# A change to a kernel

A Trainium2 kernel in raw Bass. Each change is traced through the code before it is run; then its result is given, and at the end why.

## The inputs

From the reference program:

~~~python
D_MODEL = 1024
BATCH = 1
SEQ = 512
DEPTH = 2
CHUNK = 64
HEAD_DIM = 64
N_HEADS_A = 8
N_IDX_HEADS = 8
D_IDX = 64
TOPK_MAX = 256
Q_BLOCK = 128
N_HEADS_B = 8
N_PAST_CHUNKS = 8
BAND = (N_PAST_CHUNKS + 1) * CHUNK
REL_LO = -(CHUNK - 1)
REL_HI = 256
N_REL = REL_HI - REL_LO + 1
ROT_DIM = HEAD_DIM // 4
ROPE_THETA = 500000.0
D_FF = -(-8 * D_MODEL // (3 * 256)) * 256
EPS = 1e-6
W_A = N_HEADS_A * HEAD_DIM
W_B = N_HEADS_B * HEAD_DIM
INDEX_SCALE = (D_IDX ** -0.5) * (N_IDX_HEADS ** -0.5)
IN_SIZES = (W_A, HEAD_DIM, HEAD_DIM, N_IDX_HEADS * D_IDX, D_IDX, N_IDX_HEADS,
            W_B, W_B, W_B, D_MODEL, D_MODEL)
D_IN = sum(IN_SIZES)
DEPTH_2 = 1
QBLK = 128
ATT_HEADS = 16
ATT_HEAD_DIM = 64
ATT_WIDTH = ATT_HEADS * ATT_HEAD_DIM
POOL_WINDOWS = (2, 4, 8, 16)
POOL_GROUPS = len(POOL_WINDOWS)
POOL_WIDTH = D_MODEL
POOL_GROUP_DIM = POOL_WIDTH // POOL_GROUPS
SSM_EXPAND = 2
SSM_INNER = SSM_EXPAND * D_MODEL
SSM_HEAD_DIM = 64
SSM_GROUPS = 4
SSM_STATE = 128
def setup_inputs(seed=0):
    out = dict(first_inputs(seed))
    for name, value in second_inputs(seed + 1).items():
        if name != "x":
            out[name + "_2"] = value
    return out
def setup_inputs(seed=0):
    import zlib
    import numpy as np
    out = dict(_drawn_inputs(seed))
    spreads = {}
    factors = {'g_mix': 8.0,
     'b_in': 5.912,
     'qn_a': 8.0,
     'kn_a': 8.0,
     'qn_b': 8.0,
     'kn_b': 8.0,
     'rel_bias': 8.0,
     'g_ffn': 6.229,
     'b_forget_2': 56.264,
     'pool_scale_2': 38.312,
     'conv_b_2': 58.595,
     'd_skip_2': 64.0,
     'ssm_norm_w_2': 39.888,
     'b_ada_2': 4.354,
     'ln_ffn_b_2': 2.848,
     'b_router_2': 3.211,
     'w_attn_o_2': 8.0,
     'dt_bias_2': 6.555,
     'a_log_2': 7.026}
    for name, (base, spread) in spreads.items():
        noise = np.random.default_rng([zlib.crc32(name.encode()), seed]).standard_normal(out[name].shape)
        drawn = base * np.exp(spread * noise) if base else spread * noise
        out[name] = jnp.asarray(drawn.astype(out[name].dtype))
    for name, factor in factors.items():
        out[name] = (out[name] * factor).astype(out[name].dtype)
    return out
~~~

## The kernel

This version passes the check below. Parts that the changes do not touch are left out, as marked.

~~~python
import numpy as np
import concourse.bass as bass
from concourse import mybir
from contextlib import ExitStack, contextmanager
F32 = mybir.dt.float32
F32R = mybir.dt.float32r
I32 = mybir.dt.int32
ALU = mybir.AluOpType
ACT = mybir.ActivationFunctionType
AX = mybir.AxisListType
ds = bass.ds
P = 128
D, SEQ, KC = 1024, 512, 8
QT = SEQ // P
# ... lines 15 to 30 left out
    at, out = 0, {}
# ... lines 32 to 39 left out
VEC2, NV2 = column_map([("b_ada", 48), ("pool_scale", 8), ("ln_mix_g", 8), ("ln_mix_b", 8), ("ln_ffn_g", 8),
                        ("ln_ffn_b", 8), ("b_forget", 1), ("dt_bias", 1), ("a_log", 1), ("ssm", 4 * SP_N),
# ... lines 42 to 47 left out
        self.stages, self.inc, self.base, at = stages, {}, {}, dict(start or {})
# ... lines 49 to 54 left out
    def at(self, stage, counter, turn=0, layer=0):
        value = self.base[stage].get(counter, 0) + turn * self.inc[stage].get(counter, 0)
        return layer * self.total.get(counter, 0) + value
# ... lines 58 to 73 left out
LAYER = Plan([
    ("norm1", 1, dict(aux=1)),
# ... lines 76 to 89 left out
    ("ssd", 4, dict(unit=10, lin=10, aux=1)),
    ("ssdout", 8, dict(unit=3, lin=2)),
    ("out", 8, dict(unit=1, lin=1)),
    ("router", 1, dict(aux=5)),
], {k: LAYERS * n for k, n in LAYER.total.items()})
def pool_lin(g, what):
    at = SECOND.at("pool", "lin")
    if what in ("u0", "u1"):
        return at + (int(what[1]) if g == 0 else 6 * g - 3 + int(what[1]))
    return at + 2 + 6 * g + {"gate0": 0, "pool0": 3, "gate1": 4, "pool1": 5}[what] - (2 if g == 3 and what != "gate0" else 0)
def pool_unit(g, what):
    at = SECOND.at("pool", "unit")
    if what in ("u0", "u1"):
# ... lines 103 to 109 stand in the diff
EARLY, EARLY2 = 8, 16
class Stream:
    def __init__(self):
        self.offset, self.units, self.ada = 0, [], []
        self.beside, self.turn, self.last_tile, self.tiles_in = [], 0, [0] * 4, [0] * 4
        self.landed = [0] * SLOTS
        self.n_split = 0
        self.build()
    def slot(self, size):
        at = self.offset
        self.offset += size * P
        return at, size
    def tiles(self, n, early=0):
# ... lines 123 to 140 left out
    def build(self):
# ... lines 142 to 144 left out
        for layer in range(LAYERS):
            p = lambda stage, turn, n=0: LAYER.at(stage, "lin", turn, layer) + n
# ... lines 147 to 236 left out
        self.eng, self.sem, self.n = eng, sem, 0
# ... lines 238 to 254 left out
def two_blocks(nc, w_all, vec1_all, vec2_all, consts, x_in, pos_in, cond, rel, out):
    ctx = ExitStack()
    with ctx:
        sems = {}
        def sem(name):
            if name not in sems:
                sems[name] = ctx.enter_context(nc.semaphore(name))
            return sems[name]
# ... lines 263 to 280 left out
        rstd = sb("rstd", SEQ)
# ... lines 282 to 321 left out
        csil, wada, mod_next, mod_sum = part(D), part(2 * D), part(16), part(16)[:, 0:4]
# ... lines 323 to 379 left out
        x_tok = h.rearrange("p a b -> p (a b)").rearrange("p (a b) -> p a b", b=D)
# ... lines 381 to 404 left out
        position, cum, unit, chosenT = (abuf[:, n, :] for n in (10, 11, 12, 13))
# ... lines 406 to 412 left out
        lin, aux = [banks[:, 0, :], banks[:, 1, :]], banks[:, 2, :]
# ... lines 414 to 420 left out
        def v2(name, i=0, n=1):
            at = VEC2[name][0] + i
            return vec2[:, at:at + n]
# ... lines 424 to 436 left out
        def read(eng, a):
            eng.wait_ge(aux_free, a + 1)
# ... lines 439 to 455 left out
        def _(sp):
            units, ada, beside = iter(enumerate(STREAM.units)), iter(enumerate(STREAM.ada)), iter(STREAM.beside)
            def load(turns=1):
                for _ in range(turns):
                    n, (_, copies, _, _, _) = next(units)
                    if n >= BESIDE_RING:
                        produced(sp, SECOND.at("out", "lin") - 1)
                        sp.wait_ge(w_in[n % SLOTS], STREAM.units[n - SLOTS][3])
                    elif n >= SLOTS:
                        end = STREAM.units[n - SLOTS][0]
                        if isinstance(end, tuple):
                            sp.wait_ge(sem("piece_done"), end[1])
                        else:
                            produced(sp, end)
                    for (at, size), to, width, to_pitch, a, pitch, span, skip in copies:
                        src = w_all[at:at + size * P].rearrange("(p n) -> p n", p=P)[:, a:a + span]
                        if span == width:
                            dst = raw_at(n)[:, to:to + width]
                        else:
                            count = span // pitch
                            src = src.rearrange("p (a b) -> p a b", b=pitch)[:, :, skip:skip + width]
                            dst = raw_w[n % SLOTS][:, 0:count * to_pitch]\
                                .rearrange("p (a b) -> p a b", b=to_pitch)[:, :, to:to + width]
                        sp.dma_start(dst, src).then_inc(w_in[n % SLOTS], 16)
            def load_tile():
                (at, size), i, buf, last, _ = next(beside)
                if last:
# ... lines 483 to 493 stand in the diff
                    sp.dma_start(ada_first[:, 4 * i * D:4 * (i + 1) * D], src).then_inc(sem("wada_in%d" % i), 16)
            load(1)
            for layer in range(LAYERS):
                load(MIX.index("ga1") - 1)
                load_tile()
                load(2)
                for i in range(1, EARLY):
                    load_tile()
                    if i < 7:
                        load()
                sp.wait_ge(sem("masked"), LAYER.at("mix", "step", 0, layer) + 4 * QT)
                load_tile()
                sp.wait_ge(sem("normed"), layer * 5 + 5)
                load_tile()
                sp.wait_ge(o_free, LAYER.at("mix", "o", 1, layer))
                load_tile()
                load_tile()
                for t in range(8):
                    load()
# ... lines 513 to 515 left out
                    load()
                    if t < 6:
                        load_tile()
                load(8)
                for t in range(FF_T):
                    load(2)
                    if t < 16:
                        load_tile()
                load(24)
            load(7)
            for j in range(8):
                load()
                load_tile()
                load()
                load_tile()
                load()
            load(2)
            sp.wait_ge(sem("masked"), SECOND.at("att", "step", 8))
            load_tile()
            sp.wait_ge(sem("vt_done"), 8)
            load_tile()
            sp.wait_ge(o_free, SECOND.at("att", "o", 8))
            load_tile()
            load_tile()
            for t in range(8):
                load()
# ... lines 542 to 544 left out
            load(20 + 40 + 24 + 8 - 3)
            def expert(b):
                return sp.value_load(expert_of[0:1, ds(b, 1)], min_val=0, max_val=E_N - 1)
            def part_of(e, n):
                return w_all[ds(e * EXPERT + (STREAM.experts + n * (EXPERT // 3)), EXPERT // 3)].rearrange("(p n) -> p n", p=P)
            def gate_and_up(b, first=False):
                e = expert(b)
                for u in range(4):
                    if not first:
                        sp.wait_ge(sem("unit_used"), 4 * b + (u - 3))
                    half = u % 2
                    sp.dma_start(slot_raw[u], part_of(e, u // 2)[:, half * (SLOT // 2):(half + 1) * (SLOT // 2)])\
                        .then_inc(w_in[u], 16)
            def down_in(b, par, freed=None):
                e = expert(b)
                if freed is not None:
                    sp.wait_ge(sem("d_done"), freed)
                sp.dma_start(down[par], part_of(e, 2)).then_inc(sem("wd_in%d" % par), 16)
            for p in range(2):
                produced(sp, SECOND.end["lin"] - 2 + p)
            router_told(sp, "experts_known")
            sp.wait_ge(sem("htok_done"), 2 * QT)
            gate_and_up(0, True)
            down_in(0, 0)
            gate_and_up(1)
            gate_and_up(2)
            down_in(1, 1)
            with sp.Fori(0, (N_BLK - 3) // 2) as i:
                for n in range(2):
                    b = 2 * i + (n + 3)
                    gate_and_up(b)
                    down_in(b - 1, n, b - 1)
            down_in(N_BLK - 1, 0, N_BLK - 1)
            for t in range(QT):
                sp.wait_ge(sem("y_done"), 2 * t + 2)
                sp.dma_start(out[:, :, t * P:(t + 1) * P], x[:, :, t * P:(t + 1) * P]).then_inc(out_done, 16)
            sp.wait_ge(out_done, 16 * QT)
        @block.tensor
        def _(pe):
            pe.sem_inc(sem("d_done"), 1)
            def bank_for(p):
                if p >= 2:
                    taken(pe, p - 2)
                return lin[p % 2]
            def aux_for(a):
                if a:
                    read(pe, a - 1)
            def keep_going(n):
                for _ in range(n):
                    pe.matmul(ob, ones, cst[:, 0:SEQ], start=True, stop=True)
            def passes(bank, u, a, m, chunk, first, last):
# ... lines 596 to 692 left out
            for layer in range(LAYERS):
                at = lambda stage, counter, turn=0: LAYER.at(stage, counter, turn, layer)
                if layer == 0:
                    pe.wait_ge(sem("cst_in"), 16)
                    for k in range(KC):
                        column_sum(0, lambda k: h[:, k, :], k,
                                   lambda k: pe.wait_ge(sem("x_squared"), k + 1))
# ... lines 700 to 743 left out
                keep_going(6 if layer else 12)
# ... lines 745 to 875 left out
                two_sums(at("norm2", "aux"), h[:, 6, :], h[:, 7, :], 12 * layer + 6,
                         lambda: pe.wait_ge(sem("x_squared"), (layer + 1) * (2 * KC)))
                keep_going(6)
# ... lines 879 to 892 left out
                if layer + 1 < LAYERS:
                    two_sums(LAYER.at("norm1", "aux", 0, layer + 1), squares[:, 6, :], squares[:, 7, :], 12 * layer + 12,
                             lambda: pe.wait_ge(sem("x_squared"), (layer + 1) * (2 * KC) + KC))
# ... lines 896 to 904 left out
            keep_going(6)
# ... lines 906 to 975 left out
            for g in range(4):
# ... lines 977 to 979 left out
                if g == 3:
                    keep_going(6)
# ... lines 982 to 1059 left out
            for t in range(8):
# ... lines 1061 to 1064 left out
                if t == 0:
                    spread_row(v2("ln_mix_g", 0, KC), sc_b)
                    spread_row(v2("ln_mix_b", 0, KC), pt_b)
# ... lines 1068 to 1073 left out
            def out_chunks(n, ks, merged_ready=False):
                (t, c), p = OUT[n], at("out", "lin", n)
                bank, tokens = lin[p % 2], slice(t * P, (t + 1) * P)
                if ks[0] == 0:
                    bank_for(p)
                for k in ks:
                    u = at("out", "unit", 4 * c + k // 2)
                    if merged_ready:
                        pe.wait_ge(sem("m_split"), LAYERS * KC + k + 1)
                    pe.wait_ge(w_lower, STREAM.units[u][4])
                    cols = slice(k % 2 * SEQ, (k % 2 + 1) * SEQ)
                    upper, lower = hi_at(u)[:, cols], lo_at(u)[:, cols]
                    pe.matmul(bank, mg2_hi[:, k, tokens], upper, start=(k == 0), stop=False)
                    pe.matmul(bank, mg2_hi[:, k, tokens], lower, start=False, stop=False)
                    mm = pe.matmul(bank, mg2_lo[:, k, tokens], upper, start=False, stop=(k == KC - 1))
                if ks[-1] == KC - 1:
                    mm.then_inc(lin_full[p % 2], 1)
# ... lines 1091 to 1107 left out
            def logits(t):
# ... lines 1109 to 1111 left out
                for k in range(KC):
                    mm = pe.matmul(aux[:, t * E_N:(t + 1) * E_N], hT[:, k, t * P:(t + 1) * P], v2("w_router", k * E_N, E_N),
                                   start=(k == 0), stop=(k == KC - 1))
                if t == QT - 1:
                    mm.then_inc(aux_full, 1)
            def turn_token_normal(t):
                turn_normal(t, normal[t % 2], (sem("x_scaled"), 8) if t < 2 else (sem("hT_done"), 2 * t - 2))
            out_chunks(0, range(0, 6), True)
            out_chunks(1, range(0, 6))
            out_chunks(0, range(6, KC), True)
            out_chunks(1, range(6, KC))
            pe.wait_ge(sem("x_back"), 16 * LAYERS + 16)
            pe.wait_ge(sem("rows_kept"), 3)
            turn_x(0)
            turn_x(1)
            out_chunks(2, range(KC))
            turn_x(2)
# ... lines 1129 to 1144 stand in the diff
            for t in range(QT):
                for half in range(2):
                    n = 2 * t + half
                    if n >= 4:
                        pe.wait_ge(sem("htok_done"), n - 3)
                    bank = (sc_b, pt_b)[half][t % 2]
                    for k in range(4):
                        mm = pe.transpose(bank[:, k * P:(k + 1) * P], hT[:, 4 * half + k, t * P:(t + 1) * P], ident)
                    mm.then_inc(sem("ht_done"), 1)
            for n in range(2):
                taken(pe, SECOND.end["lin"] - 2 + n)
            spread_row(mod[:, 40:48], lin)
            router_told(pe, "chosen")
# ... lines 1158 to 1229 left out
                turn_hidden(b)
            with pe.Fori(0, (N_BLK - 3) // 2) as i:
                for n in range(2):
                    b = 2 * i + (n + 3)
                    gate_or_up(b, 0)
                    gate_or_up(b, 1)
                    rows_in(b + 1, n)
                    down_block(b - 1, n)
                    turn_hidden(b)
            down_block(N_BLK - 1, 0)
            keep_going(12)
            for t in range(QT):
                if t == 0:
# ... lines 1243 to 1248 stand in the diff
        def pieces_of(n_units=len(STREAM.units)):
            state = [0]
            def up_to(last, take):
                while state[0] <= min(last, n_units - 1):
                    u = state[0]
                    state[0] += 1
                    if not STREAM.units[u][2]:
                        take(u, u % SLOTS, filled(u))
            return up_to
        @block.scalar
        def _(act):
            mine = Steps(act, sem("act_steps"))
            act.dma_start(csil, cond[:, 0:D]).then_inc(sem("cond_in"), 16)
            act.dma_start(cst[:, :], consts).then_inc(sem("cst_in"), 16)
            act.dma_start(x[:, :, :], x_in).then_inc(sem("x_in"), 16)
            act.dma_start(pts[1].bitcast(I32), pos_in).then_inc(boot, 16)
            act.dma_start(vec[:, :], vec1_all[0:P * NV1].rearrange("(p n) -> p n", p=P)).then_inc(vec_in, 16)
            act.dma_start(vec2[:, :], vec2_all).then_inc(sem("vec2_in"), 16)
            def load_vectors(layer):
                src = vec1_all[ds(layer * (P * NV1), P * NV1)].rearrange("(p n) -> p n", p=P)
                if layer:
                    act.dma_start(vec[:, :], src).then_inc(vec_in, 16)
                act.wait_ge(vec_in, layer * 32 + 16)
# ... lines 1272 to 1288 stand in the diff
                act.preload_act_table_set("natural_log_exp_and_others")
            def root(scale, eps, a):
                summed(act, a)
                act.activation(rstd[:, :], aux, ACT.Sqrt, scale=scale, bias=eps).then_inc(aux_free, 1)
            def rough_inverse_root(a):
                summed(act, a)
                act.activation(rstd[:, :], aux, ACT.Identity, scale=1.0 / HD, bias=EPS)
                act.activation(rs[:, :], aux, ACT.Ln, scale=1.0 / HD, bias=EPS).then_inc(aux_free, 1)
                read(act, a)
                act.activation(rs[:, :], rs[:, :], ACT.Exp, scale=-0.5).then_inc(sem("rs_done"), 1)
            def affine(dst, scaled, scale, shift, signal, upper=None):
                for k in range(KC):
# ... lines 1301 to 1307 left out
            v2_at = lambda name: (lambda k: v2(name, k))
# ... lines 1309 to 1336 left out
                    taken(act, after)
                act.activation(sg[n][:, :], lin[p % 2], func, bias=bias).then_inc(lin_free[p % 2], 1)
            def upper_merged(done_at, dst, src, t):
                act.wait_ge(sem("merged_done"), done_at + t + 1)
                act.activation(dst[:, t, :], src[:, t, :], ACT.Copy).then_inc(sem("m_upper"), 1)
            for layer in range(LAYERS):
                at = lambda stage, counter, turn=0: LAYER.at(stage, counter, turn, layer)
                if layer:
                    act.wait_ge(sem("x_out"), 128)
                root(1.0 / D, EPS, at("norm1", "aux"))
                if layer == 0:
                    act.wait_ge(sem("vec2_in"), 16)
# ... lines 1349 to 1355 stand in the diff
                affine(h, layer * 2 * KC, gain_at(0), mod_at(0), sem("h_upper"), hx_hi)
                if layer == 0:
                    upper_to(2)
                    act.wait_ge(sem("mod_summed"), 1)
                act.dma_start(relb, rel[ds(layer * (P * 8 * SEQ), P * 8 * SEQ)]
                              .rearrange("(p a b) -> p a b", p=P, a=8)).then_inc(rel_in, 16)
                log_and_exp()
                act.wait_ge(vec_in, layer * 32 + 32)
                st = at("mix", "step")
                def take(name):
                    n = MIX.index(name)
                    bias = "va" if name == "vw" else name[:2]
# ... lines 1368 to 1370 left out
                    upper_to(at("mix", "unit") + n + 3)
                def square(name):
# ... lines 1373 to 1375 left out
                    act.activation(sq[:, :], src, ACT.Square).then_inc(sem("sq_done"), 1)
                def keep_gate(t):
# ... lines 1378 to 1381 left out
                    upper_to(at("mix", "unit") + n + 3)
# ... lines 1383 to 1454 left out
                for t in range(8):
# ... lines 1456 to 1459 left out
                    upper_to(u + 3)
# ... lines 1461 to 1466 left out
                    if t == 7:
                        act.dma_start(x[:, :, :], x_kept if layer else x_in).then_inc(sem("x_back"), 16)
                    upper_to(u + 4)
                upper_merged(layer * KC, mg_hi, merged, 7)
                for t in range(8):
                    taken(act, at("out", "lin", t))
                    act.activation(h[:, t, :], x[:, t, :], ACT.Square).then_inc(sem("x_squared"), 1)
                    upper_to(at("out", "unit", t) + 3)
                    if t == 1:
                        act.wait_ge(sem("mod_summed"), layer + 2)
                        act.dma_start(csil, cond[:, ds(layer * D + D, D)]).then_inc(sem("c_in"), 16)
                        if layer + 1 < LAYERS:
                            load_vectors(layer + 1)
                    elif t == 3:
                        act.wait_ge(sem("c_in"), layer * 16 + 16)
                        act.activation(csil, csil, ACT.Silu).then_inc(sem("c_ready"), 1)
# ... lines 1483 to 1489 left out
                for t in range(FF_T):
                    p, u = at("gu", "lin", t), at("gu", "unit", t)
                    gate(p, t % 2, ACT.Silu, after=p - 3 if t >= 2 else None)
                    upper_to(u + 3)
                    if t in range(1, 5):
                        upper_hidden(t - 1)
                    upper_to(u + 4)
# ... lines 1497 to 1499 left out
                for t in range(8):
                    upper_to(at("down", "unit", t) + 4)
                    if t:
                        taken(act, at("down", "lin", t - 1))
                        keep(t - 1)
                        if layer + 1 < LAYERS:
                            act.activation(squares[:, t - 1, :], x[:, t - 1, :], ACT.Square).then_inc(sem("x_squared"), 1)
                    if t == 4:
                        square_roots()
                    upper_to(at("down", "unit", t) + 5)
                taken(act, at("down", "lin", 7))
                keep(7)
                if layer + 1 < LAYERS:
                    act.activation(squares[:, 7, :], x[:, 7, :], ACT.Square).then_inc(sem("x_squared"), 1)
            at = lambda stage, counter, turn=0: SECOND.at(stage, counter, turn)
            SC0 = 2 * LAYERS * KC
            def layer_norm(stage, n, dst, scale, shift, signal, upper=None):
                for k in range(KC):
                    act.wait_ge(sem("centred"), n * KC + k + 1)
                    act.activation(merged2[:, k, :], dst[:, k, :], ACT.Square).then_inc(sem("centred_squared"), 1)
                root(1.0 / D, LN_EPS, at(stage, "aux") + 1)
                affine(dst, SC0 + n * KC, scale, shift, signal, upper)
            upper_to(at("fd", "unit") + 2)
# ... lines 1523 to 1525 left out
            act.activation(gain[0:32, 0:1], v2("a_log")[0:32], ACT.Exp).then_inc(sem("fd_act"), 1)
            act.wait_ge(sem("f_bias"), 16)
            produced(act, p)
            act.activation(raw[0][0:48, :], lin[p % 2][0:48, :], ACT.Identity, bias=v2("dt_bias")[0:48])\
                .then_inc(lin_free[p % 2], 1)
            upper_to(at("fd", "unit") + 3)
# ... lines 1532 to 1545 left out
            def take(n):
# ... lines 1547 to 1554 left out
                upper_to(at("att", "unit") + n + 3)
            def keep_att_gate(t):
# ... lines 1557 to 1559 left out
                upper_to(at("attgate", "unit", t) + 3)
# ... lines 1561 to 1582 left out
            for t in range(8):
# ... lines 1584 to 1588 left out
                upper_to(u + 3)
            def pool_inputs(g):
                for t in range(2):
# ... lines 1592 to 1595 left out
                    upper_to(pool_unit(g, "u%d" % t) + 3)
            def pool_gate(g, t):
                gate(pool_lin(g, "gate%d" % t), t, ACT.Sigmoid,
                     after=pool_lin(g - 1, "pool%d" % t) if g else at("attout", "lin", 6 + t))
                upper_to(pool_unit(g, "gate%d" % t) + (3 if t == 0 else 2))
# ... lines 1601 to 1628 left out
            for i in range(4):
                p, u = at("ssd", "lin", i), at("ssd", "unit", i)
                def conv_out(t):
                    taken(act, p + t)
                    dst = xsT[:, t, :] if t < 4 else (bmT, cmT)[t - 4]
                    act.activation(dst, cv[t % 2], ACT.Silu, bias=v2("ssm", i * SP_N + 5 * t + 4))\
                        .then_inc(sem("silu_done"), 1)
                for t in range(6):
                    produced(act, p + t)
                    upper_to(u + t + 3)
# ... lines 1639 to 1643 left out
                def gate_z(t):
                    if i * 4 + t >= 2:
                        act.wait_ge(sem("yz_done"), i * 4 + t - 1)
                    gate(p + 6 + t, t % 2, ACT.Silu)
                    upper_to(u + t + 9)
                def squared(t):
                    act.wait_ge(sem("yz_done"), i * 4 + t + 1)
                    act.activation(y_squared[t], yg[:, t, :], ACT.Square).then_inc(sem("yg_squared"), 1)
# ... lines 1652 to 1668 left out
            for t in range(8):
# ... lines 1670 to 1686 left out
                upper_to(u + 4)
# ... lines 1688 to 1692 left out
                upper_to(u + 5)
            upper_merged(LAYERS * KC, mg2_hi, merged2, 7)
            square_roots()
            upper_to(at("out", "unit") + 3)
            def scale_x(t):
                for half in range(2):
                    act.wait_ge(sem("x_turned"), 2 * t + half + 1)
                    act.activation(x_tok[:, t, half * SEQ:(half + 1) * SEQ], (sc_b, pt_b)[t % 2][half], ACT.Copy, scale=ALPHA)\
                        .then_inc(sem("x_scaled"), 1)
            def deviation(t, i):
                act.wait_ge(sem("spread_known"), i + 1)
                m = moments[:, t, 12:16]
                act.activation(m[:, 2:3], m[:, 1:2], ACT.Sqrt, scale=1.0, bias=LN_EPS).then_inc(sem("deviation"), 1)
            def normalise(t, i, dst):
# ... lines 1707 to 1714 stand in the diff
                normalise(t, t, normal[t % 2])
            def turned_half(i, half, scale, shift, signal):
                t = i % QT
                act.wait_ge(sem("normal_turned"), 2 * i + half + 1)
                for k in range(4):
                    n = 4 * half + k
                    ins = act.activation(hT[:, n, t * P:(t + 1) * P], (sc_b, pt_b)[half][t % 2][:, k * P:(k + 1) * P],
                                         ACT.Identity, scale=scale(n), bias=shift(n))
                ins.then_inc(signal, 1)
# ... lines 1724 to 1741 stand in the diff
            act.activation(rt[0], rt[0], ACT.Exp).then_inc(sem("probs_exp"), 1)
            for t in range(QT):
                for half in range(2):
                    act.wait_ge(sem("ht_done"), 2 * t + half + 1)
                    act.activation(htok[:, t, half * SEQ:(half + 1) * SEQ], (sc_b, pt_b)[half][t % 2], ACT.Copy)\
                        .then_inc(sem("htok_done"), 1)
            keep_row(3, made_row, lin)
            def upper_rows(b):
                act.wait_ge(sem("rows_turned"), b + 1)
                for half in range(2):
                    act.activation(xT_hi[:, half * SEQ:(half + 1) * SEQ], pt_b[half], ACT.Copy).then_inc(sem("xTa_done"), 1)
            def upper_weights(b, units):
                for u in units:
# ... lines 1755 to 1758 left out
            def gate_half(b):
                act.wait_ge(sem("unit_used"), 4 * b + 2)
                act.activation(sg[0][:, :], lin[0], ACT.Silu).then_inc(sem("silu_read"), 1)
# ... lines 1762 to 1772 left out
                upper_weights(b + 1, (2, 3))
            for b in (1, 2):
                step(b)
            with act.Fori(1, (N_BLK - 1) // 2 - 1) as i:
                for n in range(2):
                    step(2 * i + (n + 1))
            step(N_BLK - 2)
            act.wait_ge(sem("hidden"), N_BLK - 1)
            gate_half(N_BLK - 1)
            upper_rows(N_BLK)
            square_roots()
            def y_made(t, halves=2):
                for half in range(halves):
# ... lines 1786 to 1794 stand in the diff
            mine = Steps(dve, sem("dve_steps"))
            tell = mine.tell
            TT, TS, STT = dve.tensor_tensor, dve.tensor_scalar, dve.scalar_tensor_tensor
            MUL, ADD, SUB, MAX, MIN = ALU.mult, ALU.add, ALU.subtract, ALU.max, ALU.min
            for name in ("prep_done", "xd_done"):
                dve.sem_inc(sem(name), 2)
            dve.sem_inc(sem("ub_free"), 4)
            dve.sem_inc(sem("yd2_done"), 1)
            def modulate(weights, k0, tiles, signal, bias=None):
                for n in range(tiles):
                    w = weights[:, n * D:(n + 1) * D]
                    mine(dve.tensor_tensor_reduce(w, w, csil, 1.0, 0.0, MUL, ADD, mod_sum[:, n:n + 1]))
# ... lines 1807 to 1813 left out
            def modulate_beside(k, bias=None):
# ... lines 1815 to 1821 left out
                mine(dve.tensor_tensor_reduce(w, w, csil, 1.0, start, MUL, ADD, dst))
# ... lines 1823 to 1833 left out
            def scaled_tiles(dst, src, a, lower=None, inverted=False):
                if not inverted:
                    read(dve, a)
                    mine(dve.reciprocal(rstd[:, :], rstd[:, :]))
                for k in range(KC):
                    TT(dst[:, k, :], src[:, k, :], rstd[:, :], MUL).then_inc(sem("scaled"), 1)
# ... lines 1840 to 1844 left out
            def layer_norm(stage, n, dst, lower=None):
# ... lines 1846 to 1848 left out
                read(dve, a)
# ... lines 1850 to 1853 left out
            def rotate(a, src, dst):
# ... lines 1855 to 1857 left out
                read(dve, a)
                tell(TT(dst, dst, tmp[:, :], ADD), sem("prep_done"))
            def take_transposed(a, dst, src):
                summed(dve, a)
                dve.tensor_copy(dst, src).then_inc(aux_free, 1)
                read(dve, a)
# ... lines 1864 to 1874 left out
            def sums_inverted(step, s):
                n = 2 * (s % QT)
                dve.wait_ge(sem("exp_done"), step + 1)
                return dve.reciprocal(rcp[:, n:n + 2], esum[:, n:n + 2])
# ... lines 1879 to 1891 left out
            def angles():
                TWO_PI = 2 * np.pi
                c1 = 6.28125
                c2 = float(np.float32(np.round((TWO_PI - c1) * 2 ** 20) / 2 ** 20))
                c3 = float(TWO_PI - c1 - c2)
                MAGIC = 1.5 * 2 ** 23
                ang, turns = sm[0], sm[1]
                dve.wait_ge(boot, 16)
                dve.wait_ge(sem("cst_in"), 16)
                mine(dve.tensor_copy(ang, pts[1].bitcast(I32)))
                mine(TS(ang, ang, col("inv_freq"), None, MUL))
                mine(TS(turns, ang, 1 / TWO_PI, MAGIC, MUL, ADD))
                mine(TS(turns, turns, MAGIC, None, SUB))
                for c in (c1, c2, c3):
                    mine(STT(ang, turns, -c, ang, MUL, ADD))
                PI = 3.1415925
                TS(tmp[:, :], ang, PI, -PI, MIN, MAX).then_inc(sem("angle_done"), 1)
            def turns_made():
                dve.wait_ge(sem("sin_done"), 1)
                mine(TT(cosT[:, :], cosT[:, :], cosT[:, :], MUL))
                mine(TS(cosT[:, :], cosT[:, :], -2.0, 1.0, MUL, ADD))
            dve.wait_ge(sem("c_ready"), 1)
            hold(dve)
# ... lines 1915 to 1928 stand in the diff
                mine(TT(mod[:, 0:16], mod_next, v1("b_ada", 0, 16), ADD))
                gains(0, 8, v1("g_mix", 0, 8))
                scaled_tiles(h, x, at("norm1", "aux"), lower_h(hx_hi, layer * 2 * KC), layer == 0)
                dve.wait_ge(vec_in, layer * 32 + 32)
                st = at("mix", "step")
                for name in ("qn_b", "qn_a"):
                    mine(TS(v1(name), v1(name), HD ** -0.5, None, MUL))
                def lin_of(name):
                    return at("mix", "lin") + MIX.index(name)
                def raw_of(name):
                    return raw[(at("mix", "prep") + PREPARED.index(name)) % 2]
                def sums(name):
                    return at("mix", "aux") + SUMS.index(name)
                def head_normed(name, dst, g, signal):
                    dve.wait_ge(sem("rs_done"), layer * len(NORMED) + NORMED.index(name) + 1)
                    mine(TT(tmp[:, :], rs[:, :], rs[:, :], MUL))
                    mine(STT(tmp[:, :], rstd[:, :], -0.5, tmp[:, :], MUL, MUL))
# ... lines 1946 to 1973 left out
                read(dve, sums("t_vw"))
# ... lines 1975 to 2083 left out
                for t in range(8):
                    residual(at("out", "lin", t), t, mod[:, 16 + t:17 + t])
                    if t >= 2:
                        dve.wait_ge(sem("x_squared"), layer * (2 * KC) + KC + t)
                        added(h[:, t - 1, :], h[:, t - 2, :], h[:, t - 1, :], 12 * layer + t - 1)
                scaled_tiles(h, x, at("norm2", "aux"), lower_h(hf_hi, (layer * 2 + 1) * KC))
                dve.wait_ge(sem("c_ready"), layer + 2)
# ... lines 2091 to 2103 left out
                for t in range(8):
                    residual(at("down", "lin", t), t, mod[:, 40 + t:41 + t])
                    if t >= 2 and layer + 1 < LAYERS:
                        dve.wait_ge(sem("x_squared"), (layer + 1) * (2 * KC) + t)
# ... lines 2108 to 2113 left out
            mine(TT(mod[:, 0:16], mod_next, v2("b_ada", 0, 16), ADD))
# ... lines 2115 to 2135 left out
            read(dve, a + 1)
# ... lines 2137 to 2139 left out
            read(dve, a + 2)
# ... lines 2141 to 2147 left out
            def turn_values(j):
# ... lines 2149 to 2151 left out
                read(dve, a)
# ... lines 2153 to 2159 left out
            for s in range(STEPS):
# ... lines 2161 to 2169 left out
                if r % 2:
                    modulate_beside(16 + s // 2, v2)
# ... lines 2172 to 2186 left out
            for t in range(8):
                if t == 0:
                    values_of(7)
                for k in range(16 + EARLY2 + 2 * t, 18 + EARLY2 + 2 * t):
                    modulate_beside(k, v2)
# ... lines 2192 to 2213 left out
            def pool_gated(g, t):
# ... lines 2215 to 2217 left out
                mine(STT(lin[q % 2], lin[q % 2], v2("pool_scale", k), sg[t][:, :], MUL, MUL))
# ... lines 2219 to 2231 left out
            def group_root(i):
                read(dve, at("ssd", "aux", i))
                mine(dve.reciprocal(aux, rstd[:, :]))
            def group_norm(i, tiles):
                for t in tiles:
                    mine(STT(yT[:, i * 4 + t, :], yg[:, t, :], v2("ssm", i * SP_N + 34 + t), aux, MUL, MUL))
                if 3 in tiles:
                    dve.sem_inc(sem("yT_done"), 1)
            for i in range(4):
                p = at("ssd", "lin", i)
                gpar = lambda n: v2("ssm", i * SP_N + n)
# ... lines 2243 to 2324 left out
            def mixed(n):
                (t, c), p = OUT[n], at("out", "lin", n)
                cols = slice(c * SEQ, (c + 1) * SEQ)
                produced(dve, p)
                TT(sg[n % 2], lin[p % 2], gate_row[:, cols], MUL).then_inc(lin_free[p % 2], 1)
                taken(dve, p)
                dve.wait_ge(sem("x_scaled"), 2 * t + c + 1)
                mine(TT(x_tok[:, t, cols], x_tok[:, t, cols], sg[n % 2], ADD))
                mine(dve.bn_stats(stats(t, c), x_tok[:, t, cols]))
            def moments_known(t):
                tell(dve.bn_aggr(moments[:, t, 12:14], moments[:, t, 0:12]), sem("spread_known"))
            def inverted(t, i):
                dve.wait_ge(sem("deviation"), i + 1)
                mine(dve.reciprocal(root_of(t), root_of(t)))
            def shifted(t, i):
                inverted(t, i)
                tell(STT(shift_of(t), mean(t), -1.0, root_of(t), MUL, MUL), sem("shift_known"))
            def token_norms(t):
                moments_known(t)
                mine(STT(x_tok[:, t, :], x_tok[:, t, :], mean(t), g_row, SUB, MUL))
                inverted(t, 2 * t)
                mine(STT(x_tok[:, t, :], x_tok[:, t, :], root_of(t), b_row, MUL, ADD))
                for c in range(2):
                    mine(dve.bn_stats(stats(t, c), x_tok[:, t, c * SEQ:(c + 1) * SEQ]))
# ... lines 2349 to 2361 stand in the diff
            mixed(7)
            token_norms(3)
            def turned_half(i, scale, shift, signal):
                t = i % QT
                dve.wait_ge(sem("normal_turned"), 2 * i + 2)
                for k in range(4):
                    ins = TS(hT[:, 4 + k, t * P:(t + 1) * P], pt_b[t % 2][:, k * P:(k + 1) * P], scale(4 + k), shift(4 + k), MUL, ADD)
                tell(ins, signal)
            turned_half(QT - 1, lambda k: gain[:, 8 + k:9 + k], lambda k: mod[:, 24 + k:25 + k], sem("hT_done"))
            mine(dve.memset(unit, 1.0))
            mine(dve.tensor_tensor_scan(iota, unit[:, 0:P], unit[:, 0:P], -1.0, MUL, ADD))
            rep = lambda v: v.unsqueeze(2).broadcast_to([P, QT, E_N])
# ... lines 2374 to 2378 left out
            read(dve, a + 0)
# ... lines 2380 to 2385 left out
            step(dve.reciprocal(s4[1], s4[0]))
            step(TT(probs, probs, rep(s4[1]), MUL))
            step(TT(sel, probs, v2("b_router", 0, E_N).unsqueeze(1).broadcast_to([P, QT, E_N]), ADD))
# ... lines 2389 to 2426 left out
            read(dve, a + 1)
# ... lines 2428 to 2432 left out
            read(dve, a + 2)
# ... lines 2434 to 2439 left out
            read(dve, a + 3)
# ... lines 2441 to 2443 left out
            read(dve, a + 4)
# ... lines 2445 to 2457 left out
            step(dve.reciprocal(s4[1], s4[0]))
# ... lines 2459 to 2461 left out
            for t in range(QT):
                mine(TS(x_tok[:, t, :], x_tok[:, t, :], ALPHA, None, MUL))
# ... lines 2464 to 2513 left out
            made_half(N_BLK - 1, 0)
            second = merged2.rearrange("p a b -> p (a b)").rearrange("p (a b) -> p a b", b=D)
            def combine(t):
                dve.wait_ge(sem("gathered%d" % t), 16)
                mine(STT(x_tok[:, t, :], htok[:, t, :], weight1[:, t:t + 1], x_tok[:, t, :], MUL, ADD))
                if t:
                    shifted(t - 1, 2 * QT + t - 1)
                dve.wait_ge(sem("paired%d" % t), 16)
                mine(STT(x_tok[:, t, :], second[:, t, :], weight2[:, t:t + 1], x_tok[:, t, :], MUL, ADD))
                for c in range(2):
                    mine(dve.bn_stats(stats(t, c), x_tok[:, t, c * SEQ:(c + 1) * SEQ]))
                moments_known(t)
# ... lines 2526 to 2531 stand in the diff
            up_to = pieces_of()
            def lower(u, s, n):
                pool.wait_ge(w_upper, STREAM.units[u][4])
                pool.tensor_tensor(lo_at(u)[:, 0:n], raw_at(u)[:, 0:n], hi_at(u)[:, 0:n], ALU.subtract)\
                    .then_inc(w_lower, 1)
            def lower_to(u):
                up_to(u, lower)
            def normalised(step, s):
                p, w, n = pb[s % 3], P * (s % QT + 1), 2 * (s % QT)
                pool.wait_ge(sem("rcp_done"), step % STEPS + step // STEPS * (4 * QT) + 1)
                pool.tensor_tensor(p[:, :, 0:w], p[:, :, 0:w], rcp[:, n:n + 2].unsqueeze(2).broadcast_to([P, 2, w]),
                                   ALU.mult).then_inc(sem("pn_pool"), 1)
            for layer in range(LAYERS):
                at = lambda stage, counter, turn=0: LAYER.at(stage, counter, turn, layer)
# ... lines 2546 to 2669 left out
def kernel(**inputs):
# ... lines 2671 to 2701 left out
        for name, at, n in (("qa", QA, 4), ("qi", QI, 4), ("qb", QB, 4), ("kb", KB, 4), ("vb", VB, 4), ("ga", GA, 8),
                            ("gb", GB, 8)):
# ... lines 2704 to 2711 left out
        at = np.clip(np.arange(P)[:, None] - np.arange(SEQ)[None] + SEQ - P, -63, 256) + 63
# ... lines 2713 to 2735 left out
    for name in ("pool_scale", "ln_mix_g", "ln_mix_b", "ln_ffn_g", "ln_ffn_b"):
# ... lines 2737 to 2750 left out
    arrays = {
# ... lines 2752 to 2755 left out
        "x_in": np.ascontiguousarray(g["x"][0].T.reshape(KC, P, SEQ).transpose(1, 0, 2)),
# ... lines 2757 to 2767 left out
~~~

## The check

Each version is built for the chip and then run in the instruction-level simulator with its race detector on. The run must end, and the outputs must be finite and agree with the reference within bounds. A version can fail by a data race, a semaphore race, a deadlock, NaN or inf, wrong values, a read of memory that it has not written, or a refusal by the build. The simulator fills memory that was never written with NaN and refuses most reads of bytes that still belong to an earlier tile.

## Change 1, to the kernel above

~~~diff
--- before.py
+++ after.py
@@ -103,7 +103,7 @@
         return at + (int(what[1]) if g == 0 else 5 * g - 2 + int(what[1]))
     return at + 2 + 5 * g + {"gate0": 0, "w": 3, "gate1": 4}[what] - (2 if g == 3 and what != "gate0" else 0)
 SLOTS = 4
-OUT = [(0, 0), (1, 0), (0, 1), (1, 1), (2, 0), (2, 1), (3, 0), (3, 1)]
+OUT = [(0, 0), (1, 0), (2, 0), (0, 1), (1, 1), (2, 1), (3, 0), (3, 1)]
 BESIDE_RING = SECOND.at("out", "unit", 4)
 UNIT = KC * P
 DOWN_PARTS = (8, 8, 6)
@@ -483,11 +483,11 @@
                     sp.wait_ge(sem("wada_free"), last)
                 sp.dma_start(tiles_at[buf], w_all[at:at + size * P].rearrange("(p n) -> p n", p=P)[:, i * D:(i + 1) * D])\
                     .then_inc(sem("wada_in%d" % buf), 16)
+            load(2)
             for i in range(4):
                 _, ((at, size), _) = next(ada)
                 src = w_all[at:at + size * P].rearrange("(p n) -> p n", p=P)
                 if i == 3:
-                    load(2)
                     sp.dma_start(ada_first[:, 12 * D:14 * D], src[:, 0:2 * D]).then_inc(sem("wada_in3"), 16)
                     sp.dma_start(ada_first[:, 14 * D:16 * D], src[:, 2 * D:4 * D]).then_inc(sem("last_in"), 16)
                 else:
@@ -1129,16 +1129,17 @@
             out_chunks(3, range(KC))
             turn_x(3)
             out_chunks(4, range(KC))
+            out_chunks(5, range(KC))
             turn_token_normal(0)
-            out_chunks(5, range(KC))
+            out_chunks(6, range(KC))
             logits(0)
             turn_token_normal(1)
-            out_chunks(6, range(KC))
+            out_chunks(7, range(KC))
             logits(1)
             turn_token_normal(2)
-            out_chunks(7, range(KC))
+            keep_going(2)
             logits(2)
-            keep_going(6)
+            keep_going(4)
             turn_token_normal(3)
             keep_going(2)
             logits(3)
@@ -1243,6 +1244,7 @@
                     pe.wait_ge(sem("yd2_done"), N_BLK + 1)
                     pe.wait_ge(sem("xTd_done"), 2 * (N_BLK + 1))
                 turn_normal(QT + t, x_tok[:, t, :], (sem("y_done"), 2 * t - 2) if t >= 2 else (sem("yd2_done"), N_BLK + 1))
+                keep_going(3)
         def filled(u):
             return max(to + width if span == width else span // pitch * to_pitch
                        for _, to, width, to_pitch, _, pitch, span, _ in STREAM.units[u][1])
@@ -1272,17 +1274,18 @@
                 act.dma_start(v1("va")[HD:HD + 8], src[0:8, VEC1["wi"][0]:VEC1["wi"][0] + 1],
                               allow_slow_non_contiguous=True).then_inc(vec_in, 16)
             act.sem_inc(sem("silu_done"), 2)
-            act.wait_ge(sem("cond_in"), 16)
-            act.activation(csil, csil, ACT.Silu).then_inc(sem("c_ready"), 1)
-            act.wait_ge(sem("x_in"), 16)
-            for k in range(KC):
-                act.activation(h[:, k, :], x[:, k, :], ACT.Square).then_inc(sem("x_squared"), 1)
             up_to = pieces_of()
             def upper(u, s, n):
                 act.wait_ge(w_in[s], STREAM.units[u][3])
                 act.activation(hi_at(u)[:, 0:n], raw_at(u)[:, 0:n], ACT.Copy).then_inc(w_upper, 1)
             def upper_to(u):
                 up_to(u, upper)
+            upper_to(1)
+            act.wait_ge(sem("cond_in"), 16)
+            act.activation(csil, csil, ACT.Silu).then_inc(sem("c_ready"), 1)
+            act.wait_ge(sem("x_in"), 16)
+            for k in range(KC):
+                act.activation(h[:, k, :], x[:, k, :], ACT.Square).then_inc(sem("x_squared"), 1)
             def square_roots():
                 act.preload_act_table_set("sqrt_and_others")
             def log_and_exp():
@@ -1349,7 +1352,6 @@
                     act.dma_start(v2("dt_bias")[32:48], vec2_all[0:16, VEC2["b_forget"][0]:VEC2["b_forget"][0] + 1],
                                   allow_slow_non_contiguous=True).then_inc(sem("f_bias"), 16)
                     load_vectors(0)
-                    upper_to(1)
                     act.wait_ge(sem("angle_done"), 1)
                     mine(act.activation(sinT[:, :], tmp[:, :], ACT.Sin))
                     act.activation(cosT[:, :], tmp[:, :], ACT.Sin, scale=0.5).then_inc(sem("sin_done"), 1)
@@ -1707,8 +1709,9 @@
                 act.wait_ge(sem("shift_known"), i + 1)
                 m = moments[:, t, 12:16]
                 act.activation(dst, x_tok[:, t, :], ACT.Identity, scale=m[:, 2:3], bias=m[:, 3:4]).then_inc(sem("normal_done"), 1)
-            def token_normal(t):
+            def first_normal(t):
                 deviation(t, 2 * t)
+            def second_normal(t):
                 deviation(t, 2 * t + 1)
                 if t >= 2:
                     act.wait_ge(sem("normal_turned"), 2 * t - 2)
@@ -1724,18 +1727,18 @@
             def hT_made(t, halves=2):
                 for half in range(halves):
                     turned_half(t, half, gain_at(8), mod_at(24), sem("hT_done"))
+            upper_to(at("out", "unit") + 5)
             scale_x(0)
             scale_x(1)
             upper_to(at("out", "unit") + 7)
             scale_x(2)
-            token_normal(0)
             scale_x(3)
-            token_normal(1)
-            hT_made(0)
-            hT_made(1)
-            token_normal(2)
-            hT_made(2)
-            token_normal(3)
+            first_normal(0)
+            second_normal(0)
+            for t in range(1, QT):
+                first_normal(t)
+                hT_made(t - 1)
+                second_normal(t)
             log_and_exp()
             hT_made(3, 1)
             router_told(act, "logit_done")
@@ -1786,9 +1789,9 @@
                     turned_half(QT + t, half, v2_at("ln_ffn_g"), v2_at("ln_ffn_b"), sem("y_done"))
             for t in range(QT):
                 deviation(t, 2 * QT + t)
+                normalise(t, QT + t, x_tok[:, t, :])
                 if t:
-                    y_made(t - 1)
-                normalise(t, QT + t, x_tok[:, t, :])
+                    y_made(t - 1, 1 if t == 3 else 2)
             y_made(QT - 1, 1)
         @block.vector
         def _(dve):
@@ -1915,14 +1918,13 @@
             for n in range(3):
                 dve.wait_ge(sem("wada_in%d" % n), 16)
                 modulate(ada_first[:, 4 * n * D:4 * (n + 1) * D], 4 * n, 4, None)
-                if n == 1:
-                    angles()
-            read(dve, LAYER.at("norm1", "aux"))
-            mine(dve.reciprocal(rstd[:, :], rstd[:, :]))
+            angles()
             dve.wait_ge(sem("wada_in3"), 16)
             modulate(ada_first[:, 12 * D:14 * D], 12, 2, None)
             dve.wait_ge(sem("last_in"), 16)
             modulate(ada_first[:, 14 * D:16 * D], 14, 2, sem("mod_summed"))
+            read(dve, LAYER.at("norm1", "aux"))
+            mine(dve.reciprocal(rstd[:, :], rstd[:, :]))
             for layer in range(LAYERS):
                 at = lambda stage, counter, turn=0: LAYER.at(stage, counter, turn, layer)
                 dve.wait_ge(vec_in, layer * 32 + 16)
@@ -2349,13 +2351,11 @@
                 moments_known(t)
                 shifted(t, 2 * t + 1)
             dve.wait_ge(sem("rows_kept"), 3)
-            mixed(0)
-            mixed(1)
-            mixed(2)
+            for n in range(4):
+                mixed(n)
             token_norms(0)
-            mixed(3)
+            mixed(4)
             token_norms(1)
-            mixed(4)
             mixed(5)
             token_norms(2)
             mixed(6)
@@ -2526,6 +2526,7 @@
             for t in range(QT):
                 combine(t)
             shifted(QT - 1, 3 * QT - 1)
+            turned_half(2 * QT - 2, lambda k: v2("ln_ffn_g", k), lambda k: v2("ln_ffn_b", k), sem("y_done"))
             turned_half(2 * QT - 1, lambda k: v2("ln_ffn_g", k), lambda k: v2("ln_ffn_b", k), sem("y_done"))
         @block.gpsimd
         def _(pool):
~~~

### Trace

1. The diff in order:
 - `OUT`: tile/column order of the eight out products (banks `lin`, `lin_free`, `x_scaled`).
 - SP: `load(2)` moves ahead of the `ada_first` loads.
 - PE: out products regrouped; `keep_going` counts change; `keep_going(3)` added per final turn (bank `ob`).
 - ACT: `upper_to(1)` moves before Silu and the squares.
 - ACT: `token_normal` splits in two; the `scale_x`/`hT_made` order changes; `upper_to(out+5)` added.
 - ACT, final loop: `normalise` before `y_made`; tile 2 gets one half only.
 - DVE: `angles()` and the `rstd` reciprocal move; `mixed` order changes; `turned_half(2 * QT - 2, ...)` added on `y_done`.

2. `OUT` with `mixed`. Tile 0 is n=0,3; tile 1 is n=1,4; tile 2 is n=2,5; tile 3 is n=6,7. `token_norms(0)` follows mixed 0..3, `token_norms(1)` follows mixed(4), `token_norms(2)` follows mixed(5), the last follows 6 and 7. Both halves' `bn_stats` precede each `bn_aggr`.

3. Can `mixed(2)` block PE? It waits `x_scaled >= 5`, so `scale_x(2)`, so `turn_x(2)`, which PE issues after `out_chunks(2)`. That product's bank needs mixed(0)'s `lin_free`, which needs only product 0. `mixed` frees its bank before the `x_scaled` wait, so `out_chunks(4)` needs just the first instruction of mixed(2). No cycle here.

4. Splitting the normals. First trip: `token_norms(0)` tells `spread_known` 1; `first_normal(0)` gives deviation 1; DVE tells 2; `second_normal(0)` gives deviation 2; `shift_known` 1 releases `normalise`. PE reaches `turn_token_normal(0)` after `out_chunks(5)`, whose bank needs mixed(3), already before `token_norms(0)`. Middle: `first_normal(1)` needs spread 3, which needs product 4, done. `hT_made(0)` needs PE's turn 0, which waits `normal_done` and `x_scaled` 8; both precede it on ACT. Products 6 and 7 need the banks freed by mixed 4 and 5. Last: `first_normal(3)` needs spread 7, hence products 6 and 7; PE issues both before `turn_token_normal(2)`. `hT_made(2)` then gets its turn, and turn 3 needs `hT_done >= 4`, met by `hT_made(0)` and `hT_made(1)`. No cycle.

5. `upper_to(out+5)` before `scale_x(0)`: could its load wait for work behind that point? Loads from `BESIDE_RING`, units out+4 on, wait `produced(sp, SECOND.at("out", "lin") - 1)` and an earlier `w_in`, neither depending on `scale_x`. The conversions keep their order, so the `w_upper` counts match. The placement of that ring is left out.

6. Start of the kernel. `load(2)` covers units 0 and 1; with n < SLOTS no wait guards them, and unit order is unchanged. ACT's `upper_to(1)` waits only for `w_in`, supplied by SP's first DMAs. Do the bf-upper slots overlap `ada_first`? The old `upper_to(1)` also ran with nothing ordering it against the modulation reads (the wait for `angle_done` came after it), so the earlier position opens no new pair there. The addresses are left out.

7. DVE start. `angles()` now follows the third modulation; its waits are `boot` and `cst_in`. ACT waits `angle_done` only, and the three `wada_in` DMAs do not depend on ACT past `csil`. The reciprocal of `rstd` still comes before `scaled_tiles(..., layer == 0)`, and `read` still waits ACT's `aux_free`. Closed.

8. PE's `keep_going(3)` writes `ob` with `start=True`; the `keep_going(12)` just before the loop writes the same bank, and the turns use `sc_b`/`pt_b`. No reader of `ob` is printed in the tail.

9. The final tiles. ACT issues `normalise(3)` and then `y_made(2, 1)`, then `y_made(3, 1)`. Who writes half 1 of tile 2? DVE: `turned_half(2 * QT - 2, ...)`, with i=6, t=2, waiting `normal_turned >= 14`, four TS ops, then `tell(ins, signal)` on `y_done`. So all eight halves have a writer. The `y_done` increments are: ACT four for tiles 0 and 1; tile 2, one by ACT and one by DVE; tile 3, one by each.

10. Does PE's wait `y_done >= 2t-2` still mean what it did? For t=2 it is 2: only ACT's tile 0 halves can supply it. For t=3 it is 4: could DVE's tile 2 increment stand in for ACT's second tile 1 half? DVE reaches that op after `shifted(QT - 1, 3 * QT - 1)`, which waits deviation 12, issued by ACT after `y_made(1)`. ScalarE is strict FIFO by the Trainium skill's PSUM page, and deviation 12 is signalled at completion behind those halves. That one closes.

11. SP's wait: `sp.wait_ge(sem("y_done"), 2 * t + 2)`, then a DMA of `x[:, :, t * P:(t + 1) * P]`. At t=0 it is 2 and at t=1 it is 4, ACT only. At t=2 it is 6. Intended: four plus ACT's (2, half 0) and DVE's (2, half 1). Can ACT's (3, half 0) be the sixth instead? It waits `normal_turned >= 2*7+1 = 15`. PE's turn for tile 3 waits `normal_done` and `y_done >= 4`; `normalise(3)` needs `shift_known`, told by DVE before `turned_half(6)`. Nothing in this chain waits for `turned_half(6)`. So ACT may post 5 and 6 while DVE still works on half 1 of tile 2.

12. The mirror case also holds: DVE's halves (2,1) and (3,1) could make 6 without ACT's (2,0), since DVE waits only 14 and 16 on `normal_turned`. Before the change, the only mixed wait was 8, the total, which needs all increments. At 6 of 8 the wait can be met by different increments, and the DMA may then read tile 2 of the output before its second half is stored.

13. Weighing. The out-stage order, normal split and start-up moves close on the printed waits. The fault is `y_done >= 6`, fed by two unordered engines. It exists in the dependency graph on every schedule, while stale output or an overlapping access needs particular timing. Forecast: the race detector reports a semaphore race on `y_done`, with a data race on the output tile as the second candidate.

Verdict before the run: it fails with a semaphore race (chance of passing: 6 in 100).

### Result

The version failed with a semaphore race.

~~~text
SemaphoreRace: SP (I-1462) waits for semaphore $135 y_done >= 6, which can be met by Activation (I-17911) (incremented it to 5), DVE (I-23088) (incremented it to 6) and also by Activation (I-17911) (incremented it to 5), Activation (I-17916) (incremented it to 7): on hardware the wait may pass after either.
~~~

## Trying a fix

Steps 11 and 12 found this fault: SP's `y_done >= 6` is I-17911's 5 plus either DVE I-23088's 6 or Activation I-17916's. A repair must count each engine separately; both DVE halves move to DVE-only `shift_known`, whose count is already 8.

~~~diff
--- before.py
+++ after.py
@@ -577,5 +577,7 @@
             down_in(N_BLK - 1, 0, N_BLK - 1)
             for t in range(QT):
-                sp.wait_ge(sem("y_done"), 2 * t + 2)
+                sp.wait_ge(sem("y_done"), min(2 * t + 2, t + 3))
+                if t >= 2:
+                    sp.wait_ge(sem("shift_known"), 2 * QT + t - 1)
                 sp.dma_start(out[:, :, t * P:(t + 1) * P], x[:, :, t * P:(t + 1) * P]).then_inc(out_done, 16)
             sp.wait_ge(out_done, 16 * QT)
@@ -2527,6 +2529,6 @@
                 combine(t)
             shifted(QT - 1, 3 * QT - 1)
-            turned_half(2 * QT - 2, lambda k: v2("ln_ffn_g", k), lambda k: v2("ln_ffn_b", k), sem("y_done"))
-            turned_half(2 * QT - 1, lambda k: v2("ln_ffn_g", k), lambda k: v2("ln_ffn_b", k), sem("y_done"))
+            turned_half(2 * QT - 2, lambda k: v2("ln_ffn_g", k), lambda k: v2("ln_ffn_b", k), sem("shift_known"))
+            turned_half(2 * QT - 1, lambda k: v2("ln_ffn_g", k), lambda k: v2("ln_ffn_b", k), sem("shift_known"))
         @block.gpsimd
         def _(pool):
~~~

ACT alone now raises `y_done` to 2, 4, 5 and 6, and DVE alone raises `shift_known` to 9 and 10 after the eight shifts, so each SP wait has one source. PE's waits at 2 and 4 still count ACT's first two tiles. The risk is a left-out tell on `shift_known` that shifts its count, or a later fault hidden so far; the printed `normalise` counts speak against the former. Chance of passing: 88 in 100.

The patched version passed the check.

In the printed lines no `y_done` wait mixes engines now, and the pass agrees; the patched version was not run on a chip. This cures the fault and gives up no part of the change; `shift_known` now also counts stored halves. That its count of 8 is free of left-out tells is read from printed lines. "A repair must count each engine separately" is too strong: two orderings would also close 6, with ACT's tile 3 half after DVE's tile 2 half and DVE's tile 3 half after ACT's tile 2 half. The first alone would leave the mirror case of step 12.

## Why change 1 failed

The rule is the check's: a wait's count may not be reached through different increments that nothing orders. Before the change, ACT stored both halves of tile 2 in `y_made(t - 1)` ahead of `normalise` for tile 3, and DVE's only half needed tile 3 turned, so 6 was ACT's alone; 8, the total, needed all.

A chip could be harmed: the Trainium skill's overview says engines synchronise only through semaphores, so the output DMA could read an unfinished half. Whether a chip's timing would ever allow it was not tried. The aliasing of `hT` and `x` is left out.

The trace in hindsight. Step 11 decided it, and step 10 separates the sound PE waits from it: 2 and 4 are met by ACT alone.

Step 12's mirror case, DVE's two halves without ACT's (2,0), also follows from the code, but the message does not name it; the patch removes it too.

Steps 5 and 6 rested on left-out lines (ring placement, slot addresses). The patched version keeps those moves and passes, which settles them for the simulator only.

To carry over. When part of one engine's work moves to a second engine but keeps its completion semaphore, recount each intermediate threshold for every subset of increments that can reach it, especially if the first engine's order was also changed so that later increments no longer follow earlier ones.
